# A change to a kernel

A Trainium2 kernel in raw Bass. Each change is traced through the code before it is run; then its result is given, and at the end why.

## The inputs

From the reference program:

~~~python
D_MODEL = 1024
BATCH = 1
SEQ = 256
DEPTH = 1
ATTN_HEADS = 8
ATTN_HEAD_DIM = 64
ATTN_WIDTH = ATTN_HEADS * ATTN_HEAD_DIM
MOBA_BLOCK = 256
MOBA_TOP_K = 3
Q_BLOCK = 128
MLSTM_HEADS = 4
MLSTM_HEAD_DIM = 128
MLSTM_WIDTH = MLSTM_HEADS * MLSTM_HEAD_DIM
MLSTM_CHUNK = 128
CONV_WIDTH = 4
FFN_HIDDEN = -(-8 * D_MODEL // (3 * 256)) * 256
NORM_EPS = 1e-6
IN_SPLITS = (ATTN_WIDTH, ATTN_WIDTH, ATTN_WIDTH,
             MLSTM_WIDTH, MLSTM_WIDTH, MLSTM_WIDTH, MLSTM_WIDTH,
             MLSTM_HEADS, MLSTM_HEADS, D_MODEL, D_MODEL)
IN_WIDTH = sum(IN_SPLITS)
kernel_name = 'hybrid_moba_mlstm_swiglu'
_drawn_inputs = setup_inputs
def setup_inputs(seed: int = 0) -> dict:
    key = jax.random.key(seed)
    ks = jax.random.split(key, 16)
    f32 = jnp.float32
    nrm = lambda k, shp: jax.random.normal(k, shp, f32)
    return {
        'x': nrm(ks[0], (BATCH, SEQ, D_MODEL)),
        'mix_norm_g': 1.0 + 0.02 * nrm(ks[1], (DEPTH, D_MODEL)),
        'w_in': nrm(ks[2], (DEPTH, D_MODEL, IN_WIDTH)) * D_MODEL ** -0.5,
        'conv_qk': nrm(ks[3], (DEPTH, CONV_WIDTH, 2 * MLSTM_WIDTH)) * CONV_WIDTH ** -0.5,
        'b_igate': 0.1 * nrm(ks[4], (DEPTH, MLSTM_HEADS)),
        'b_fgate': jnp.linspace(3.0, 6.0, MLSTM_HEADS, dtype=f32)[None, :] + 0.1 * nrm(ks[5], (DEPTH, MLSTM_HEADS)),
        'mlstm_norm_g': 1.0 + 0.02 * nrm(ks[6], (DEPTH, MLSTM_WIDTH)),
        'w_out_attn': nrm(ks[7], (DEPTH, ATTN_WIDTH, D_MODEL)) * ATTN_WIDTH ** -0.5,
        'w_out_mlstm': nrm(ks[8], (DEPTH, MLSTM_WIDTH, D_MODEL)) * MLSTM_WIDTH ** -0.5,
        'w_o': nrm(ks[9], (DEPTH, D_MODEL, D_MODEL)) * D_MODEL ** -0.5,
        'ffn_norm_g': 1.0 + 0.02 * nrm(ks[10], (DEPTH, D_MODEL)),
        'w_ffn_gate': nrm(ks[11], (DEPTH, D_MODEL, FFN_HIDDEN)) * D_MODEL ** -0.5,
        'w_ffn_up': nrm(ks[12], (DEPTH, D_MODEL, FFN_HIDDEN)) * D_MODEL ** -0.5,
        'w_ffn_down': nrm(ks[13], (DEPTH, FFN_HIDDEN, D_MODEL)) * FFN_HIDDEN ** -0.5,
        'final_norm_g': 1.0 + 0.02 * nrm(ks[14], (D_MODEL,)),
    }
def setup_inputs(seed=0):
    import zlib
    import numpy as np
    out = dict(_drawn_inputs(seed))
    spreads = {}
    factors = {'mix_norm_g': 2.738,
     'b_igate': 64.0,
     'mlstm_norm_g': 5.43,
     'ffn_norm_g': 4.402,
     'final_norm_g': 8.265}
    for name, (base, spread) in spreads.items():
        noise = np.random.default_rng([zlib.crc32(name.encode()), seed]).standard_normal(out[name].shape)
        drawn = base * np.exp(spread * noise) if base else spread * noise
        out[name] = jnp.asarray(drawn.astype(out[name].dtype))
    for name, factor in factors.items():
        out[name] = (out[name] * factor).astype(out[name].dtype)
    return out
~~~

## The kernel

This version passes the check below. Parts that the changes do not touch are left out, as marked.

~~~python
from contextlib import ExitStack
import concourse.bass as bass
from concourse import mybir
ALU = mybir.AluOpType
ACT = mybir.ActivationFunctionType
F32 = mybir.dt.float32
F32R = mybir.dt.float32r
BF16 = mybir.dt.bfloat16
P = 128
S = 256
T = S // P
D = 1024
KT = D // P
H_A, D_A = 8, 64
H_M, D_M = 4, 128
# ... lines 16 to 27 left out
CH = 2048
RAW = 3
RING = 6
BLOCKS = [Q_M, K_M, Q_A, K_A, V_A, V_M, O_M, G_A, G_A + 512, G_M, G_M + 512]
FEATURE_MAJOR = 4
GATES = 7
NB = len(BLOCKS)
C_OUT = 2 * NB
# ... lines 36 to 43 stand in the diff
WARM = 23
# ... lines 45 to 82 stand in the diff
    out_d = out[0].rearrange("(t p) n -> p t n", p=P)
    w_in_k = w_in[0].rearrange("(k p) n -> p k n", p=P)
    wo_k = w_o[0].rearrange("(k p) n -> p k n", p=P)
    woa_k = w_out_attn[0].rearrange("(k p) n -> p k n", p=P)
    wom_k = w_out_mlstm[0].rearrange("(k p) n -> p k n", p=P)
    gate_k = w_ffn_gate[0].rearrange("(k p) n -> p k n", p=P)
    up_k = w_ffn_up[0].rearrange("(k p) n -> p k n", p=P)
    down_k = w_ffn_down[0].rearrange("(k p) n -> p k n", p=P)
    with ExitStack() as ctx:
# ... lines 92 to 96 left out
        w_hi = sb("w_hi", [P, RING, CH], F32R)
        w_lo = sb("w_lo", [P, RING, CH], F32R)
        hT = sb("hT", [P, KT, 2, S], F32R)
        hT_hi, hT_lo = hT[:, :, 0, :], hT[:, :, 1, :]
        yT_hi = sb("yT_hi", [P, 8, S], F32R)
        yT_lo = sb("yT_lo", [P, 8, S], F32R)
        x_sb = sb("x_sb", [P, T * D])
        region_a = sb("region_a", [P, T * D])
        region_b = sb("region_b", [P, T * D])
# ... lines 106 to 115 left out
        hS = nc.alloc_sbuf_tensor_at("hS", [P, 2, 4, 512], F32R, offset=at_w_ml)
        assert nc.sbuf_base - at_w_ml == 2 * 4 * 512 * 4 and at_w_ml - at_v_att == CH * 4
        hid_n = sb("hid_n", [P, 512])
# ... lines 119 to 143 left out
        gate0, up0, gate1, up1 = (region_a[:, 512 * n:512 * (n + 1)] for n in range(4))
# ... lines 145 to 166 left out
        pa = ctx.enter_context(nc.psum_tensor("pa", [P, 4, 512], F32))
# ... lines 168 to 170 left out
        def pT_of(p):
            if p % 2 == 0:
                return pT
            return (region_a, region_b)[p // 2][:, 0:768].rearrange("p (e n) -> p e n", e=2)
# ... lines 175 to 177 left out
                return pa[:, 0:2, 2 * n:3 * n]
            return pa[:, (3, 0, 1)[h], 0:2 * n].rearrange("p (t n) -> p t n", t=T)
# ... lines 180 to 193 stand in the diff
        gain_loaded = sem("gain_loaded")
        gain_turned = sem("gain_turned")
# ... lines 196 to 206 left out
        chunk_loaded = [sem(f"chunk_loaded{s}") for s in range(RAW + 1)]
        hi_ready = sem("hi_ready")
        lo_ready = sem("lo_ready")
        chunk_used = sem("chunk_used")
# ... lines 211 to 226 left out
        normed = sem("normed")
# ... lines 228 to 287 left out
        plain_silu = sem("plain_silu")
        plain_prod = sem("plain_prod")
        plain_turned = sem("plain_turned")
        plain_hi_set = sem("plain_hi_set")
        plain_lo_set = sem("plain_lo_set")
        h_copied = sem("h_copied")
        h_summed = sem("h_summed")
        hS_hi_set = sem("hS_hi_set")
        hS_lo_set = sem("hS_lo_set")
        w_summed = sem("w_summed")
        part_kept = sem("part_kept")
        part_added = sem("part_added")
        set_silu = sem("set_silu")
        set_prod = sem("set_prod")
        set_turned = sem("set_turned")
        set_hi_set = sem("set_hi_set")
        set_lo_set = sem("set_lo_set")
# ... lines 305 to 316 left out
        def chunk_source(c):
            if c < C_OUT:
                b, h = divmod(c, 2)
# ... lines 320 to 322 left out
            if c < C_WO:
                m, n = divmod(c - C_OUT, 2)
                return (woa_k, wom_k)[m][:, :, 512 * n:512 * (n + 1)]
# ... lines 326 to 345 stand in the diff
        @block.sync
        def _(sp):
            def load(c, src):
                if c >= RAW:
                    sp.wait_ge(lo_ready, c - RAW + 1)
                if c == RAW:
                    sp.wait_ge(first_half_lo, 1)
                if c == 0:
                    sp.dma_start(as_source(w_raw[:, 0, 0:CH // 2], src), src[:, 0:2]).then_inc(first_half_loaded, 16)
                    sp.dma_start(as_source(w_raw[:, 0, CH // 2:CH], src), src[:, 2:4]).then_inc(chunk_loaded[0], 16)
                else:
                    sp.dma_start(as_source(w_raw[:, c % RAW, :], src), src).then_inc(chunk_loaded[c % RAW], 16)
            sp.dma_start(x_t[:, 0], x_d[:, 0]).then_inc(x_loaded[0], 16)
            sp.dma_start(x_t[:, 1], x_d[:, 1]).then_inc(x_loaded[1], 16)
            for c in range(C_FFN + 4):
                load(c, chunk_source(c))
                if c == 1:
                    with nc.allow_non_contiguous_dma(reason="four biases"):
                        sp.dma_start(b_if[:, 0:1], b_igate.rearrange("a h -> h a")).then_inc(bif_loaded, 16)
                        sp.dma_start(b_if[:, 1:2], b_fgate.rearrange("a h -> h a")).then_inc(bif_loaded, 16)
                    with nc.allow_non_contiguous_dma(reason="eight gate columns"):
                        sp.dma_start(wif_raw, w_in_k[:, :, I_M:I_M + 2 * H_M]).then_inc(wif_loaded, 16)
                if c == 25:
                    sp.wait_ge(prob_turned, H_A // 2)
                    sp.dma_start(x_sb[:, :].rearrange("p (t n) -> p t n", t=T), x_d).then_inc(x_reloaded, 16)
                    sp.wait_ge(pv_done, H_A // 2)
                    sp.dma_start(gain_ffn, ffn_norm_g[0:1, :].to_broadcast([P, D])).then_inc(gain_ffn_loaded, 16)
# ... lines 373 to 402 stand in the diff
            sp.wait_ge(stored, 16 * 4)
        @block.gpsimd
        def _(pool):
# ... lines 406 to 446 left out
            for lo in (0, 256):
                part = alibi[:, :, lo:lo + 128]
# ... lines 449 to 452 left out
            for lo in (0, 256):
                part = wm[:, :, lo:lo + 128]
# ... lines 455 to 474 left out
        def _(act):
# ... lines 476 to 523 left out
            def softmax_exp(p):
                act.wait_ge(nsmax_set, p + 1)
                for e in range(2):
                    for lo, hi, q in ((0, 128, 0), (128, 384, 1)):
                        n = 4 * p + 2 * e + q
                        part = prob[:, p % 2, e, lo:hi]
# ... lines 530 to 583 left out
            for c in range(C_OUT):
# ... lines 585 to 596 left out
                if c == 5:
# ... lines 598 to 608 left out
                    for n in range(4):
                        act.wait_ge(conv_step, 6 * (n + 1))
                        nc.scalar.activation(qk_m[:, 2 * n:2 * n + 2, :], qk_m[:, 2 * n:2 * n + 2, :],
                                             ACT.Silu).then_inc(silu_done, 1)
# ... lines 613 to 645 left out
                elif c == 7:
                    copy_rest(7)
                    act.wait_ge(exp_m_done, 1)
                    nc.scalar.activation(e_rows[0:H_M, :], row_e, ACT.Copy).then_inc(erow_hi_set, 1)
# ... lines 650 to 668 left out
            split_hi(C_FFN + 1)
# ... lines 670 to 672 left out
            split_hi(C_FFN + 2)
            turn_hi(6, 0, (pa[:, 0, :], pa[:, 1, :]))
            square(3, 0, x2_ready, 3)
            split_hi(C_FFN + 3)
            act.wait_ge(x2_ready, 4)
            act.wait_ge(sumsq_done, 3)
# ... lines 679 to 751 stand in the diff
                    act.wait_ge(x3_squares, n)
                nc.scalar.activation(o_sb[:, 0:cols.stop - cols.start], x_t[:, n // 2, cols], ACT.Square, scale=D ** -0.5,
                                     accum_out=sumsq[:, 8 + n:9 + n]).then_inc(x3_squares, 1)
            def out_scale(t, h, ready, gain_parts):
                act.wait_ge(gained[2 * t + h], gain_parts)
                act.wait_ge(rstd_done, 5 + t)
                nc.scalar.activation(rb_t[:, t, HALVES[h]], rb_t[:, t, HALVES[h]], ACT.Copy, scale=rstd[:, 4 + t:5 + t]
# ... lines 759 to 773 left out
        def _(dve):
# ... lines 775 to 779 left out
            def split_lo(c):
                dve.wait_ge(hi_ready, c + 1)
                nc.vector.tensor_tensor(w_lo[:, slot_of(c), :], w_raw[:, c % RAW, :],
                                        w_hi[:, slot_of(c), :].bitcast(F32), ALU.subtract).then_inc(lo_ready, 1)
            def turn_lo(e, t, banks):
                for b, bank in enumerate(banks):
                    dve.wait_ge(hT_hi_set, 2 * e + b + 1)
                    part = (slice(None), slice(4 * b, 4 * b + 4), slice(t * P, (t + 1) * P))
                    nc.vector.tensor_tensor(hT_lo[part], bank.rearrange("p (k n) -> p k n", k=4),
                                            hT_hi[part].bitcast(F32), ALU.subtract).then_inc(hT_lo_set, 1)
# ... lines 790 to 812 left out
            def score_w(h):
# ... lines 814 to 816 left out
                nc.vector.scalar_tensor_tensor(out=wm[:, h, :], in0=pa[:, h, 0:384], scalar=D_M ** -0.5,
                                               in1=wm[:, h, :], op0=ALU.mult, op1=ALU.mult).then_inc(w_ready, 1)
# ... lines 819 to 834 left out
            def prob_scale(p):
                dve.wait_ge(exp_done, p + 1)
                link(nc.vector.reciprocal(sinv[:, 4 * p:4 * p + 4], ssum[:, 4 * p:4 * p + 4]))
                for e in range(2):
                    for lo, hi, q in ((0, 128, 0), (128, 384, 1)):
                        n = 4 * p + 2 * e + q
                        part = prob[:, p % 2, e, lo:hi]
# ... lines 842 to 854 left out
            def head_out(h):
# ... lines 856 to 866 left out
                for t in range(T):
                    part = o_t[:, t, h * D_M:(h + 1) * D_M]
# ... lines 869 to 879 left out
            def merge(t, n):
# ... lines 881 to 887 left out
                part = (slice(None), t, slice(512 * n, 512 * (n + 1)))
# ... lines 889 to 962 left out
            for c in range(C_OUT):
# ... lines 964 to 1033 left out
                if c == 20:
                    dve.wait_ge(lnr_set, 1)
                    dve.wait_ge(var_set, H_M)
                    for h in range(H_M):
                        for t in range(T):
                            part = o_t[:, t, h * D_M:(h + 1) * D_M]
# ... lines 1040 to 1044 left out
                if c == 3:
                    dve.wait_ge(cols_turned, 1)
                    nc.vector.tensor_scalar(rcol[:, 0:8], pa[:, 0, 0:8], -1.0, None, ALU.mult).then_inc(rcol_set, 1)
# ... lines 1048 to 1086 left out
            residual(1, 0, pp[:, 2, :], chunk_used, C_WO + 3, x2_ready)
            residual(1, 1, pp[:, 3, :], chunk_used, C_WO + 4, x2_ready)
            dve.wait_ge(x2_ready, 4)
            dve.wait_ge(sumsq_done, 3)
            nc.vector.tensor_tensor_reduce(
                out=o_sb[:, 512:512 + D // 4], in0=x_t[:, 1, QUARTERS[3]], in1=x_t[:, 1, QUARTERS[3]], scale=1.0 / D,
                scalar=sumsq[:, 6:7], op0=ALU.mult, op1=ALU.add, accum_out=meansq[:, 3:4]).then_inc(x2_rest_square, 1)
            dve.wait_ge(x2_rest_square, 1)
            dve.wait_ge(sumsq_done, 4)
            nc.vector.scalar_tensor_tensor(out=meansq[:, 3:4], in0=sumsq[:, 7:8], scalar=EPS, in1=meansq[:, 3:4],
                                           op0=ALU.add, op1=ALU.add).then_inc(x2_meansq_set, 1)
            norm(3, gain_ffn)
            turn_lo(7, 1, (pp[:, 0, :], pp[:, 1, :]))
            dve.wait_ge(h_copied, 1)
            nc.vector.tensor_tensor(sum1, pp[:, 0, :], sum2, ALU.add).then_inc(h_summed, 1)
            nc.vector.tensor_tensor(sum3, sum4, pp[:, 0, :], ALU.subtract).then_inc(h_summed, 1)
            dve.wait_ge(h_summed, 1)
            nc.vector.tensor_tensor(sum2, sum1, sum4, ALU.subtract).then_inc(h_summed, 1)
# ... lines 1105 to 1208 stand in the diff
            nc.vector.tensor_tensor(rb_t[:, 0, HALVES[0]], x_t[:, 0, HALVES[0]], gain_fin[:, HALVES[0]], ALU.mult
                                    ).then_inc(gained[0], 1)
# ... lines 1211 to 1214 left out
            nc.vector.tensor_tensor(rb_t[:, 0, HALVES[1]], x_t[:, 0, HALVES[1]], gain_fin[:, HALVES[1]], ALU.mult
# ... lines 1216 to 1218 left out
            last = (slice(None), 1, QUARTERS[3])
            dve.wait_ge(x3_part_done, 1)
            dve.wait_ge(ffn_out_done, 5)
            nc.vector.tensor_tensor(x_t[last], pa[:, 0, 0:D // 4], x_t[last], ALU.add).then_inc(x3_done[3], 1)
            dve.wait_ge(x3_done[3], 1)
            dve.wait_ge(x3_squares, 3)
            nc.vector.tensor_tensor_reduce(
                out=o_sb[:, 512:512 + D // 4], in0=x_t[last], in1=x_t[last], scale=1.0 / D, scalar=sumsq[:, 10:11],
                op0=ALU.mult, op1=ALU.add, accum_out=meansq[:, 5:6]).then_inc(x3_rest_square, 1)
# ... lines 1228 to 1239 left out
        def _(pe):
# ... lines 1241 to 1258 left out
            def token_product(o, aT_hi, aT_lo, k, t, w, s, start, stop):
                tok = slice(t * P, (t + 1) * P)
                mm(o, aT_hi[:, k, tok], w_hi[:, s, w], start=start, stop=False)
                mm(o, aT_lo[:, k, tok], w_hi[:, s, w], start=False, stop=False)
                return mm(o, aT_hi[:, k, tok], w_lo[:, s, w], start=False, stop=stop)
            def turn(src, banks, halves):
                for b, bank in enumerate(banks):
                    pe.wait_ge(normed, halves + b + 1)
# ... lines 1267 to 1347 left out
            def pv(p):
# ... lines 1349 to 1351 left out
                if p < 2:
                    first, second = (va_first[:, 2 * p + t, :] for t in range(T))
                else:
                    first, second = (pa[:, 2, (2 * (p - 2) + t) * P:(2 * (p - 2) + t + 1) * P] for t in range(T))
# ... lines 1356 to 1456 left out
            def turn_merged(t, banks):
                for n, bank in enumerate(banks):
                    pe.wait_ge(merged, 2 * t + n + 1)
                    for k in range(4):
                        part = ra_t[:, t, 512 * n + k * P:512 * n + (k + 1) * P]
                        ins = nc.tensor.transpose(bank[:, k * P:(k + 1) * P], part, ident[:, :])
                    ins.then_inc(turned, 1)
            for m, t in ((0, 0), (0, 1), (1, 0), (1, 1)):
# ... lines 1465 to 1473 left out
                for n in range(2):
                    c = C_OUT + 2 * m + n
                    pe.wait_ge(lo_ready, c + 1)
# ... lines 1477 to 1479 left out
                    ins.then_inc((mixed, chunk_used)[t], 1)
                    if m == 1 and t == 1 and n == 0:
                        turn_merged(0, (pa[:, 0, :], pa[:, 1, :]))
            for t in range(T):
                for h in range(2):
# ... lines 1485 to 1487 left out
                    for n in range(2):
# ... lines 1489 to 1491 left out
                        pe.wait_ge(lo_ready, c + 1)
                        for k in range(4):
                            ins = token_product((pa, pp)[t][:, 2 + n, :], hT_hi, hT_lo, 4 * h + k, t,
                                                slice(512 * k, 512 * (k + 1)), slot_of(c),
                                                h == 0 and k == 0, h == 1 and k == 3)
                        if t == 1:
# ... lines 1498 to 1514 stand in the diff
                    if n == 0 and t == 0 and k == 4:
                        turn(rb_t[:, 1], (pp[:, 0, :], pp[:, 1, :]), 2)
                if t == 1:
                    ins.then_inc(chunk_used, 2)
            def plain_turn(n):
                pe.wait_ge(plain_prod, n + 1)
                for f in range(2):
                    for t in range(T):
                        ins = nc.tensor.transpose(pa[:, 3, f * S + t * P:f * S + (t + 1) * P],
                                                  hid_n[:, t * 256 + f * P:t * 256 + (f + 1) * P], ident[:, :])
                ins.then_inc(plain_turned, 1)
            def set_turn(p):
                pe.wait_ge(set_prod, 2 * p + 2)
                for f in range(4):
                    for t, part in enumerate((gate0, gate1)):
# ... lines 1530 to 1546 stand in the diff
                for k in range(4):
                    w = slice(512 * k, 512 * (k + 1))
                    mm(o, a_hi[:, k, :], w_hi[:, s, w], start=(start and k == 0), stop=False, skip_group_check=True)
                    mm(o, a_lo[:, k, :], w_hi[:, s, w], start=False, stop=False, skip_group_check=True)
                    ins = mm(o, a_hi[:, k, :], w_lo[:, s, w], start=False, stop=(k == 3), skip_group_check=True)
                ins.then_inc(chunk_used, 1)
            def quarter(t, h):
# ... lines 1554 to 1611 stand in the diff
_INS = ['x', 'mix_norm_g', 'w_in', 'conv_qk', 'b_igate', 'b_fgate', 'mlstm_norm_g', 'w_out_attn',
        'w_out_mlstm', 'w_o', 'ffn_norm_g', 'w_ffn_gate', 'w_ffn_up', 'w_ffn_down', 'final_norm_g']
# ... lines 1614 to 1626 left out
~~~

## The check

Each version is built for the chip and then run in the instruction-level simulator with its race detector on. The run must end, and the outputs must be finite and agree with the reference within bounds. A version can fail by a data race, a semaphore race, a deadlock, NaN or inf, wrong values, a read of memory that it has not written, or a refusal by the build. The simulator fills memory that was never written with NaN and refuses most reads of bytes that still belong to an earlier tile.

## Change 1, to the kernel above

~~~diff
--- before.py
+++ after.py
@@ -36,8 +36,7 @@
 C_WO = C_OUT + 4
 C_FFN = C_WO + 4
 SETS = 3
-PLAIN = 2 + SETS
-FORMS = ("B11", "T1", "dA", "T2", "B22", "dB", "T3", "B21", "dN", "T4", "NG", "NU")
+PLAIN = 5
 SUMS = ("T1", "T2", "T3", "T4")
 QUARTERS = tuple(slice(D // 4 * n, D // 4 * (n + 1)) for n in range(4))
 HALVES = (slice(0, D // 2), slice(D // 2, D))
@@ -45,38 +44,53 @@
 AHEAD = 4
 def slot_of(c):
     return c % RING
-def forms_of(p):
-    if p == SETS:
-        return ("dA", "dB", "dN")
-    return tuple(n for n in FORMS if p or n != "dB")
 def places():
-    at, c = {}, C_FFN + 4
-    for p in range(SETS + 1):
-        for name in forms_of(p):
-            at[p, name] = c
-            c += 1
-    return at
+    names = [("NG", 0), ("NU", 0), ("NG", 1), ("NU", 1), ("dN", 0), ("NG", 2), ("NU", 2)]
+    for p in range(SETS):
+        names += [(n, p) for n in ("T1", "B11", "B22", "T2")] + [("dB", p - 1) if p else ("dN", 1)]
+        names += [("T3", p), ("B21", p)]
+        if p + 1 < SETS:
+            names += [("dN", p + 2), ("T4", p), ("NG", p + 3), ("NU", p + 3), ("dA", p)]
+        else:
+            names += [("T4", p), ("dN", p + 2), ("dA", p), ("dB", p)]
+    return {name: C_FFN + n for n, name in enumerate(names)}
+AT = places()
+C_SETS = C_FFN + 4
+def lo_place(name, p):
+    return 2 * AT[name, p]
+def sum_place(name, p):
+    return 2 * AT[name, p] - 3
+def sum_count(name, p):
+    return 4 * p + SUMS.index(name) + 1
+SUM_AHEAD = {AT[n, p] - 1: (n, p) for n, p in AT if n in SUMS}
+FORM = {c: form for form, c in AT.items()}
 def landings():
-    n = [(C_FFN + 4 - r + RAW - 1) // RAW for r in range(RAW)] + [0]
+    last = [max(c for c in range(C_SETS) if c % RAW == r) for r in range(RAW)]
+    free = [(2 * c, "lo", c + 1) for c in last] + [(2 * C_FFN, "normed", 4)]
+    value = [c // RAW + 1 for c in last] + [0]
     where = {}
-    a, b, c, d = 1, 2, 3, 0
-    for p in range(SETS + 1):
-        for name, buf in (("B11", a), ("B12", b), ("B22", c), ("dA", d), ("dB", a), ("B21", d), ("dN", b),
-                          ("NG", a), ("NU", c)):
-            if p == SETS and name not in ("dA", "dB", "dN") or p == 0 and name == "dB":
-                continue
-            if p == SETS:
-                buf = {"dA": a, "dB": b, "dN": c}[name]
-            n[buf] += 1
-            where[p, name] = (buf, 16 * n[buf])
-        a, b, c, d = d, b, a, c
+    def place(name, p, *uses):
+        buf = min(range(RAW + 1), key=lambda n: free[n][0])
+        value[buf] += 1
+        where[name, p] = (buf, 16 * value[buf], *free[buf][1:])
+        free[buf] = max((sum_place(n, p), "sum", sum_count(n, p)) if n in SUMS and made else
+                        (lo_place(n, p), "lo", AT[n, p] + 1) for n, made in uses)
+    for c in range(C_SETS, C_FFN + len(AT)):
+        name, p = FORM[c]
+        if name == "T1":
+            place("B11", p, ("T1", True), ("B11", False))
+            place("B12", p, ("T3", True))
+            place("B22", p, ("T3", False))
+        elif name == "B21":
+            place(name, p, ("T4", True), (name, False))
+        elif name not in SUMS + ("B11", "B22"):
+            place(name, p, (name, False))
     return where
-AT = places()
 LANDED = landings()
 def set_column(p):
-    return 512 + 768 * p
+    return 768 + 768 * p
 def plain_column(n):
-    return 256 * n if n < 2 else 1024 + 768 * (n - 2)
+    return 256 * n if n < 3 else 1280 + 768 * (n - 3)
 def build(nc, x, mix_norm_g, w_in, conv_qk, b_igate, b_fgate, mlstm_norm_g, w_out_attn,
           w_out_mlstm, w_o, ffn_norm_g, w_ffn_gate, w_ffn_up, w_ffn_down, final_norm_g, out):
     x_d = x[0].rearrange("(t p) n -> p t n", p=P)
@@ -180,14 +194,17 @@
         va_first = pa[:, :, 384:512]
         def raw_of(buf):
             return w_raw3[:, :] if buf == RAW else w_raw[:, buf, :]
-        def form_raw(p, name):
+        def form_raw(name, p):
             if name in ("T1", "T2", "T4"):
                 return region_b[:, :]
-            return raw_of(LANDED[p, "B22" if name == "T3" else name][0])
+            return raw_of(LANDED["B22" if name == "T3" else name, p][0])
         def plain_banks(n):
             return (pp if n == 1 else pa)[:, 2:4, :]
+        def plain_columns(n, name):
+            first = slot_of(AT["NG", n]) < slot_of(AT["NU", n])
+            return slice(0, 256) if first == (name == "NG") else slice(256, 512)
         def plain_yT(n):
-            return 0 if n == 0 else 4
+            return 4 + 2 * (n % 2)
         def conv_in(ft):
             return pp[:, ft, 0:S] if ft < 4 else k_in[:, ft - 4, :]
         x_loaded = [sem(f"x_loaded{t}") for t in range(T)]
@@ -326,20 +343,14 @@
             if c < C_FFN:
                 h, n = divmod(c - C_WO, 2)
                 return wo_k[:, 4 * h:4 * h + 4, 512 * n:512 * (n + 1)]
-            n, r = divmod(c - C_FFN, 2)
-            return (gate_k, up_k)[r][:, :, plain_column(n):plain_column(n) + 256]
-        def set_source(p, name):
+            return ffn_source(*FORM[c])
+        def ffn_source(name, p):
             if name in ("B11", "B12", "B21", "B22"):
                 half = slice(0, 4) if name in ("B11", "B12") else slice(4, 8)
                 return (gate_k if name in ("B11", "B21") else up_k)[:, half, set_column(p):set_column(p) + 512]
             if name in ("NG", "NU"):
-                return (gate_k if name == "NG" else up_k)[:, :, plain_column(p + 2):plain_column(p + 2) + 256]
-            if name == "dN":
-                row = plain_column(p + 1)
-            elif p == 0:
-                row = plain_column(0)
-            else:
-                row = set_column(p - 1) + (256 if name == "dB" else 0)
+                return (gate_k if name == "NG" else up_k)[:, :, plain_column(p):plain_column(p) + 256]
+            row = plain_column(p) if name == "dN" else set_column(p) + (256 if name == "dB" else 0)
             return down_k[:, row // P:row // P + 2, :]
         def as_source(ap, src):
             return ap.rearrange("p (k n) -> p k n", n=src.shape[-1])
@@ -373,30 +384,10 @@
                     sp.wait_ge(num_done, H_M)
                     sp.dma_start(gain_fin, final_norm_g.rearrange("(a n) -> a n", a=1).to_broadcast([P, D])
                                  ).then_inc(gain_fin_loaded, 16)
-            def load_form(p, name, done, value):
-                buf = LANDED[p, name][0]
-                src = set_source(p, name)
-                sp.wait_ge(done, value)
+            for (name, p), (buf, value, freed, count) in LANDED.items():
+                src = ffn_source(name, p)
+                sp.wait_ge({"lo": lo_ready, "sum": w_summed, "normed": normed}[freed], count)
                 sp.dma_start(as_source(raw_of(buf), src), src).then_inc(chunk_loaded[buf], 16)
-            for p in range(SETS):
-                if p == 0:
-                    load_form(p, "B11", lo_ready, C_FFN + 2)
-                    load_form(p, "B12", lo_ready, C_FFN + 3)
-                    load_form(p, "B22", normed, 4)
-                    load_form(p, "dA", lo_ready, C_FFN + 4)
-                else:
-                    load_form(p, "B11", w_summed, 4 * p)
-                    load_form(p, "B12", lo_ready, AT[p - 1, "dN"] + 1)
-                    load_form(p, "B22", lo_ready, AT[p - 1, "NG"] + 1)
-                    load_form(p, "dA", lo_ready, AT[p - 1, "NU"] + 1)
-                    load_form(p, "dB", lo_ready, AT[p, "B11"] + 1)
-                load_form(p, "B21", lo_ready, AT[p, "dA"] + 1)
-                load_form(p, "dN", w_summed, 4 * p + 3)
-                load_form(p, "NG", lo_ready, AT[p, "dB" if p else "B11"] + 1)
-                load_form(p, "NU", lo_ready, AT[p, "T3"] + 1)
-            load_form(SETS, "dA", w_summed, 4 * SETS)
-            load_form(SETS, "dB", lo_ready, AT[SETS - 1, "dN"] + 1)
-            load_form(SETS, "dN", lo_ready, AT[SETS - 1, "NG"] + 1)
             for ready, t, h in ((out00_ready, 0, 0), (out01_ready, 0, 1), (out11_ready, 1, 1)):
                 sp.wait_ge(ready, 1)
                 sp.dma_start(out_d[:, t, HALVES[h]], rb_t[:, t, HALVES[h]]).then_inc(stored, 16)
@@ -679,73 +670,71 @@
             nc.scalar.activation(o_sb[:, 0:D // 4], x_t[:, 1, QUARTERS[2]], ACT.Square, scale=D ** -0.5,
                                  accum_out=sumsq[:, 7:8]).then_inc(sumsq_done, 1)
             turn_hi(7, 1, (pp[:, 0, :], pp[:, 1, :]))
-            def form_hi(p, name):
-                c = AT[p, name]
+            def form_hi(c):
+                name, p = FORM[c]
                 if name in SUMS:
-                    act.wait_ge(w_summed, 4 * p + SUMS.index(name) + 1)
+                    act.wait_ge(w_summed, sum_count(name, p))
                 else:
-                    act.wait_ge(chunk_loaded[LANDED[p, name][0]], LANDED[p, name][1])
+                    act.wait_ge(chunk_loaded[LANDED[name, p][0]], LANDED[name, p][1])
                 act.wait_ge(chunk_used, c - RING + 1)
-                nc.scalar.activation(w_hi[:, slot_of(c), :], form_raw(p, name), ACT.Copy).then_inc(hi_ready, 1)
-            def plain_gate(n, used):
-                act.wait_ge(chunk_used, used)
-                nc.scalar.activation(hid_n[:, :].rearrange("p (t n) -> p t n", t=T), plain_banks(n)[:, :, 0:256],
-                                     ACT.Silu).then_inc(plain_silu, 1)
+                nc.scalar.activation(w_hi[:, slot_of(c), :], form_raw(name, p), ACT.Copy).then_inc(hi_ready, 1)
+            def plain_gate(n):
+                act.wait_ge(chunk_used, AT["NU", n] + 1)
+                nc.scalar.activation(hid_n[:, :].rearrange("p (t n) -> p t n", t=T),
+                                     plain_banks(n)[:, :, plain_columns(n, "NG")], ACT.Silu).then_inc(plain_silu, 1)
             def plain_hi(n):
                 act.wait_ge(plain_turned, n + 1)
                 f = plain_yT(n)
                 nc.scalar.activation(yT_hi[:, f:f + 2, :], pa[:, 3, :].rearrange("p (f n) -> p f n", f=2), ACT.Copy
                                      ).then_inc(plain_hi_set, 1)
-            def keep(part, bank, used):
-                act.wait_ge(chunk_used, used)
+            def keep(part, bank, name, p):
+                act.wait_ge(chunk_used, AT[name, p] + 1)
                 nc.scalar.activation(part, pa[:, bank, :], ACT.Copy).then_inc(part_kept, 1)
             nc.scalar.activation(sum4, pa[:, 0, :], ACT.Copy)
             act.wait_ge(hT_lo_set, 16)
             nc.scalar.activation(sum2, pp[:, 1, :], ACT.Copy).then_inc(h_copied, 1)
-            form_hi(0, "B11")
+            form_hi(C_SETS)
             act.wait_ge(h_summed, 4)
             nc.scalar.activation(hS[:, 0, :, :].rearrange("p f n -> p (f n)"), region_a[:, :], ACT.Copy
                                  ).then_inc(hS_hi_set, 1)
-            plain_gate(0, C_FFN + 2)
-            form_hi(0, "T1")
-            plain_hi(0)
-            form_hi(0, "dA")
-            form_hi(0, "T2")
-            plain_gate(1, C_FFN + 4)
-            form_hi(0, "B22")
-            form_hi(0, "T3")
-            following = {c - RING: form for form, c in AT.items()}
-            for p in range(SETS):
-                for name in forms_of(p):
-                    c = AT[p, name]
-                    if name == "B11":
-                        if p == 0:
-                            act.wait_ge(hS_lo_set, 1)
-                        keep(gate0, 0, c + 1)
-                    elif name == "T1":
-                        keep(up1, 1, c + 1)
-                    elif name == "T2":
-                        keep(up0, 0, c + 1)
-                    elif name == "T3":
-                        plain_hi(p + 1)
-                    elif name == "T4":
-                        act.wait_ge(chunk_used, c + 1)
-                        nc.scalar.activation(gate1, pa[:, 0, :], ACT.Silu).then_inc(set_silu, 1)
-                    elif name == "NG":
-                        act.wait_ge(set_turned, p + 1)
+            for c in range(C_FFN + 1, C_FFN + len(AT)):
+                name, p = FORM[c]
+                if name == "NG":
+                    continue
+                if name == "NU":
+                    if p == 1:
+                        plain_hi(0)
+                    elif p > 2:
+                        act.wait_ge(set_turned, p - 2)
                         nc.scalar.activation(yT_hi[:, 0:4, :],
                                              pa[:, 0:2, :].rearrange("p b (f n) -> p (b f) n", f=2), ACT.Copy
                                              ).then_inc(set_hi_set, 1)
-                    elif name == "NU":
-                        plain_gate(p + 2, c + 1)
-                        if c - 1 in following:
-                            form_hi(*following[c - 1])
-                    if name != "NG" and c in following:
-                        form_hi(*following[c])
-                    if name == "B21":
-                        act.wait_ge(part_added, 3 * p + 3)
-                        nc.scalar.activation(gate0, gate0, ACT.Silu).then_inc(set_silu, 1)
-            plain_hi(PLAIN - 1)
+                    plain_gate(p)
+                    if c + RING - 1 in FORM:
+                        form_hi(c + RING - 1)
+                elif name == "T1":
+                    if p == 0:
+                        act.wait_ge(hS_lo_set, 1)
+                    keep(up1, 1, name, p)
+                elif name == "B11":
+                    keep(gate0, 0, name, p)
+                elif name == "B22":
+                    plain_hi(p + 2)
+                elif name == "T2":
+                    keep(up0, 0, name, p)
+                elif name == "T4":
+                    act.wait_ge(chunk_used, c + 1)
+                    nc.scalar.activation(gate1, pa[:, 0, :], ACT.Silu).then_inc(set_silu, 1)
+                elif name == "dN" and p == 0:
+                    plain_hi(1)
+                if c + RING in FORM:
+                    form_hi(c + RING)
+                if name == "B21":
+                    act.wait_ge(part_added, 3 * p + 3)
+                    nc.scalar.activation(gate0, gate0, ACT.Silu).then_inc(set_silu, 1)
+            act.wait_ge(set_turned, SETS)
+            nc.scalar.activation(yT_hi[:, 0:4, :], pa[:, 0:2, :].rearrange("p b (f n) -> p (b f) n", f=2), ACT.Copy
+                                 ).then_inc(set_hi_set, 1)
             def out_square(n, ready, cols):
                 act.wait_ge(ready, 1)
                 if n:
@@ -1105,104 +1094,82 @@
             dve.wait_ge(h_summed, 3)
             nc.vector.tensor_tensor(sum4, pa[:, 1, :], sum2, ALU.subtract).then_inc(h_summed, 1)
             split_lo(C_FFN + 3)
-            def form_lo(p, name):
-                c = AT[p, name]
-                dve.wait_ge(hi_ready, c + 1)
-                nc.vector.tensor_tensor(w_lo[:, slot_of(c), :], form_raw(p, name),
-                                        w_hi[:, slot_of(c), :].bitcast(F32), ALU.subtract).then_inc(lo_ready, 1)
-            def form_sum(p, name):
+            def form_sum(name, p):
                 first, second = {"T1": ("B12", "B11"), "T2": ("B22", "T1"), "T3": ("B22", "B12"),
                                  "T4": ("B21", "T2")}[name]
-                dve.wait_ge(chunk_loaded[LANDED[p, first][0]], LANDED[p, first][1])
+                dve.wait_ge(chunk_loaded[LANDED[first, p][0]], LANDED[first, p][1])
                 if name == "T1":
-                    dve.wait_ge(chunk_loaded[LANDED[p, "B11"][0]], LANDED[p, "B11"][1])
+                    dve.wait_ge(chunk_loaded[LANDED[second, p][0]], LANDED[second, p][1])
                     if p:
-                        dve.wait_ge(lo_ready, AT[p - 1, "T4"] + 1)
-                elif name == "T2":
-                    dve.wait_ge(w_summed, 4 * p + 1)
-                    dve.wait_ge(lo_ready, AT[p, "T1"] + 1)
+                        dve.wait_ge(lo_ready, AT["T4", p - 1] + 1)
                 elif name == "T3":
-                    dve.wait_ge(lo_ready, AT[p, "B22"] + 1)
+                    dve.wait_ge(lo_ready, AT["B22", p] + 1)
+                    dve.wait_ge(w_summed, sum_count("T2", p))
                 else:
-                    dve.wait_ge(w_summed, 4 * p + 2)
-                    dve.wait_ge(lo_ready, AT[p, "T2"] + 1)
-                with_ = region_b[:, :] if second in SUMS else raw_of(LANDED[p, second][0])
-                nc.vector.tensor_tensor(form_raw(p, name), raw_of(LANDED[p, first][0]), with_, ALU.subtract
+                    dve.wait_ge(w_summed, sum_count(second, p))
+                    dve.wait_ge(lo_ready, AT[second, p] + 1)
+                with_ = region_b[:, :] if second in SUMS else raw_of(LANDED[second, p][0])
+                nc.vector.tensor_tensor(form_raw(name, p), raw_of(LANDED[first, p][0]), with_, ALU.subtract
                                         ).then_inc(w_summed, 1)
+            def form_lo(c):
+                if c in SUM_AHEAD:
+                    form_sum(*SUM_AHEAD[c])
+                dve.wait_ge(hi_ready, c + 1)
+                nc.vector.tensor_tensor(w_lo[:, slot_of(c), :], form_raw(*FORM[c]),
+                                        w_hi[:, slot_of(c), :].bitcast(F32), ALU.subtract).then_inc(lo_ready, 1)
             def plain_product(n):
                 dve.wait_ge(plain_silu, n + 1)
                 hid = hid_n[:, :].rearrange("p (t n) -> p t n", t=T)
-                nc.vector.tensor_tensor(hid, plain_banks(n)[:, :, 256:512], hid, ALU.mult).then_inc(plain_prod, 1)
+                nc.vector.tensor_tensor(hid, plain_banks(n)[:, :, plain_columns(n, "NU")], hid, ALU.mult).then_inc(plain_prod, 1)
             def plain_lo(n):
                 dve.wait_ge(plain_hi_set, n + 1)
                 f = plain_yT(n)
                 nc.vector.tensor_tensor(yT_lo[:, f:f + 2, :], pa[:, 3, :].rearrange("p (f n) -> p f n", f=2),
                                         yT_hi[:, f:f + 2, :].bitcast(F32), ALU.subtract).then_inc(plain_lo_set, 1)
-            def add_part(part, bank, used, kept):
-                dve.wait_ge(chunk_used, used)
+            def set_lo(p):
+                dve.wait_ge(set_hi_set, p + 1)
+                nc.vector.tensor_tensor(yT_lo[:, 0:4, :], pa[:, 0:2, :].rearrange("p b (f n) -> p (b f) n", f=2),
+                                        yT_hi[:, 0:4, :].bitcast(F32), ALU.subtract).then_inc(set_lo_set, 1)
+            def add_part(part, bank, c, kept):
+                dve.wait_ge(chunk_used, c + 1)
                 dve.wait_ge(part_kept, kept)
                 nc.vector.tensor_tensor(part, pa[:, bank, :], part, ALU.add).then_inc(part_added, 1)
-            form_sum(0, "T1")
-            form_lo(0, "B11")
-            plain_product(0)
-            form_lo(0, "T1")
-            plain_lo(0)
+            form_lo(C_SETS)
             dve.wait_ge(hS_hi_set, 1)
             nc.vector.tensor_tensor(hS[:, 1, :, :].rearrange("p f n -> p (f n)"), region_a[:, :],
                                     hS[:, 0, :, :].rearrange("p f n -> p (f n)").bitcast(F32), ALU.subtract
                                     ).then_inc(hS_lo_set, 1)
-            form_sum(0, "T2")
-            form_lo(0, "dA")
-            plain_product(1)
-            form_lo(0, "T2")
-            form_lo(0, "B22")
-            form_sum(0, "T3")
-            form_lo(0, "T3")
-            following = {c - RING: form for form, c in AT.items()}
-            def next_lo(c):
-                if c not in following:
-                    return
-                p, name = following[c]
-                form_lo(p, name)
-                if name == "T1":
-                    form_sum(p, "T2")
+            for c in range(C_FFN + 1, C_FFN + len(AT)):
+                name, p = FORM[c]
+                if name == "NG":
+                    continue
+                if name == "NU":
+                    if p == 1:
+                        plain_lo(0)
+                    elif p > 2:
+                        set_lo(p - 3)
+                    plain_product(p)
+                    if c + RING - 1 in FORM:
+                        form_lo(c + RING - 1)
+                elif name == "dN" and p == 0:
+                    plain_lo(1)
                 elif name == "B22":
-                    form_sum(p, "T3")
+                    plain_lo(p + 2)
+                elif name == "T3":
+                    add_part(up0, 1, AT["B22", p], 3 * p + 3)
+                    add_part(up1, 0, c, 3 * p + 1)
                 elif name == "B21":
-                    form_sum(p, "T4")
-            for p in range(SETS):
-                for name in forms_of(p):
-                    c = AT[p, name]
-                    if name == "B22":
-                        add_part(up0, 1, c + 1, 3 * p + 3)
-                        if p == 0:
-                            form_sum(1, "T1")
-                    elif name == "dB" and p + 1 < SETS:
-                        form_sum(p + 1, "T1")
-                    elif name == "T3":
-                        plain_lo(p + 1)
-                        add_part(up1, 0, c + 1, 3 * p + 2)
-                    elif name == "B21":
-                        add_part(gate0, 1, c + 1, 3 * p + 1)
-                    elif name == "dN":
-                        dve.wait_ge(set_silu, 2 * p + 1)
-                        dve.wait_ge(part_added, 3 * p + 1)
-                        nc.vector.tensor_tensor(gate0, gate0, up0, ALU.mult).then_inc(set_prod, 1)
-                    elif name == "T4":
-                        dve.wait_ge(set_silu, 2 * p + 2)
-                        dve.wait_ge(part_added, 3 * p + 2)
-                        nc.vector.tensor_tensor(gate1, gate1, up1, ALU.mult).then_inc(set_prod, 1)
-                    elif name == "NG":
-                        dve.wait_ge(set_hi_set, p + 1)
-                        nc.vector.tensor_tensor(yT_lo[:, 0:4, :],
-                                                pa[:, 0:2, :].rearrange("p b (f n) -> p (b f) n", f=2),
-                                                yT_hi[:, 0:4, :].bitcast(F32), ALU.subtract).then_inc(set_lo_set, 1)
-                    elif name == "NU":
-                        plain_product(p + 2)
-                        next_lo(c - 1)
-                    if name != "NG":
-                        next_lo(c)
-            plain_lo(PLAIN - 1)
+                    add_part(gate0, 2, c, 3 * p + 2)
+                elif name == "T4":
+                    dve.wait_ge(set_silu, 2 * p + 1)
+                    dve.wait_ge(part_added, 3 * p + 1)
+                    nc.vector.tensor_tensor(gate0, gate0, up0, ALU.mult).then_inc(set_prod, 1)
+                    dve.wait_ge(set_silu, 2 * p + 2)
+                    dve.wait_ge(part_added, 3 * p + 2)
+                    nc.vector.tensor_tensor(gate1, gate1, up1, ALU.mult).then_inc(set_prod, 1)
+                if c + RING in FORM:
+                    form_lo(c + RING)
+            set_lo(SETS - 1)
             dve.wait_ge(gain_fin_loaded, 16)
             residual(0, 0, pp[:, 0, :], ffn_out_done, 1, x3_done[0])
             dve.wait_ge(x3_done[0], 1)
@@ -1498,17 +1465,20 @@
                             ins.then_inc(chunk_used, 1)
                         elif h == 1:
                             ins.then_inc(wo_half, 1)
-            def plain(n, c, t):
+            def plain(n, t):
                 tok = slice(t * P, (t + 1) * P)
-                s = slot_of(c)
+                c = AT["NG", n]
+                low, high = sorted((slot_of(c), slot_of(c + 1)))
                 if n == 0:
                     pe.wait_ge(hT_lo_set, 14 + 2 * t)
-                elif n > 2:
+                elif t == 0 and n > 2:
+                    pe.wait_ge(part_added, 3 * (n - 2))
+                elif t == 1 and n > 1:
                     pe.wait_ge(plain_lo_set, n)
                 pe.wait_ge(lo_ready, c + 2)
                 o = plain_banks(n)[:, t, :]
                 for k in range(KT):
-                    w = (slice(None), slice(s, s + 2), slice(256 * k, 256 * (k + 1)))
+                    w = (slice(None), slice(low, high + 1, high - low), slice(256 * k, 256 * (k + 1)))
                     mm(o, hT_hi[:, k, tok], w_hi[w], start=(k == 0), stop=False)
                     mm(o, hT_lo[:, k, tok], w_hi[w], start=False, stop=False)
                     ins = mm(o, hT_hi[:, k, tok], w_lo[w], start=False, stop=(k == KT - 1))
@@ -1530,17 +1500,27 @@
                         ins = nc.tensor.transpose(pa[:, f // 2, (f % 2) * S + t * P:(f % 2) * S + (t + 1) * P],
                                                   part[:, f * P:(f + 1) * P], ident[:, :])
                 ins.then_inc(set_turned, 1)
-            def down(c, y, start=False):
+            def down(name, p, tiles=(0, 1)):
+                c = AT[name, p]
+                y = {"dA": 0, "dB": 2, "dN": plain_yT(p)}[name]
+                if name == "dN":
+                    pe.wait_ge(plain_lo_set, p + 1)
+                    if p == 0:
+                        pe.wait_ge(plain_prod, 2)
+                        pe.wait_ge(h_summed, 4)
+                else:
+                    pe.wait_ge(set_lo_set, p + 1)
                 pe.wait_ge(lo_ready, c + 1)
-                for t in range(T):
+                for t in tiles:
                     for k in range(2):
                         for n in range(2):
                             ins = token_product(pp[:, 2 * t + n, :], yT_hi, yT_lo, y + k, t,
                                                 slice(1024 * k + 512 * n, 1024 * k + 512 * (n + 1)), slot_of(c),
-                                                start and k == 0, False)
-                ins.then_inc(chunk_used, 1)
-            def product(p, name, bank, a_hi, a_lo, start):
-                c = AT[p, name]
+                                                name == "dN" and p == 0 and k == 0, False)
+                if 1 in tiles:
+                    ins.then_inc(chunk_used, 1)
+            def product(name, p, bank, a_hi, a_lo, start):
+                c = AT[name, p]
                 s = slot_of(c)
                 pe.wait_ge(lo_ready, c + 1)
                 o = pa[:, bank, :]
@@ -1554,58 +1534,57 @@
                 return tuple(part[:, 4 * h:4 * h + 4, t * P:(t + 1) * P] for part in (hT_hi, hT_lo))
             def summed(n):
                 return tuple(hS[:, r, n, :].rearrange("p (k n) -> p k n", k=4) for r in range(2))
-            plain(0, C_FFN, 0)
-            plain(0, C_FFN, 1)
-            plain(1, C_FFN + 2, 0)
+            plain(0, 0)
+            plain(0, 1)
+            plain(1, 0)
             plain_turn(0)
-            plain(1, C_FFN + 2, 1)
+            plain(1, 1)
+            down("dN", 0)
+            plain_turn(1)
+            plain(2, 0)
+            plain(2, 1)
             for p in range(SETS):
-                if p == 0:
-                    pe.wait_ge(h_summed, 4)
-                else:
-                    pe.wait_ge(set_lo_set, p)
-                product(p, "B11", 0, *quarter(0, 0), True)
                 if p == 0:
                     pe.wait_ge(hS_lo_set, 1)
                 else:
-                    pe.wait_ge(part_added, 3 * p)
-                product(p, "T1", 1, *summed(0), True)
+                    pe.wait_ge(set_lo_set, p)
+                product("T1", p, 1, *summed(0), True)
+                product("B11", p, 0, *quarter(0, 0), True)
+                plain_turn(p + 2)
+                pe.wait_ge(part_kept, 3 * p + 1)
+                product("B22", p, 1, *summed(2), False)
+                pe.wait_ge(part_kept, 3 * p + 2)
+                product("T2", p, 0, *summed(1), False)
                 if p == 0:
-                    pe.wait_ge(plain_lo_set, 1)
-                    pe.wait_ge(plain_prod, 2)
-                down(AT[p, "dA"], 0, p == 0)
-                pe.wait_ge(part_kept, 3 * p + 1)
-                product(p, "T2", 0, *summed(1), False)
-                pe.wait_ge(part_kept, 3 * p + 2)
-                product(p, "B22", 1, *summed(2), False)
-                if p:
-                    down(AT[p, "dB"], 2)
+                    down("dN", 1)
+                else:
+                    down("dB", p - 1)
                 pe.wait_ge(part_kept, 3 * p + 3)
-                product(p, "T3", 0, *summed(3), False)
-                plain_turn(p + 1)
-                pe.wait_ge(part_added, 3 * p + 1)
-                product(p, "B21", 1, *quarter(0, 1), True)
-                pe.wait_ge(plain_lo_set, p + 2)
-                down(AT[p, "dN"], 4)
+                product("T3", p, 0, *summed(3), False)
+                product("B21", p, 2, *quarter(0, 1), True)
+                if p + 1 < SETS:
+                    down("dN", p + 2)
                 pe.wait_ge(part_added, 3 * p + 2)
-                product(p, "T4", 0, *quarter(1, 1), False)
-                plain(p + 2, AT[p, "NG"], 0)
-                set_turn(p)
-                plain(p + 2, AT[p, "NG"], 1)
-            pe.wait_ge(set_lo_set, SETS)
-            down(AT[SETS, "dA"], 0)
-            plain_turn(PLAIN - 1)
-            down(AT[SETS, "dB"], 2)
-            c = AT[SETS, "dN"]
+                product("T4", p, 0, *quarter(1, 1), False)
+                if p + 1 < SETS:
+                    plain(p + 3, 0)
+                    set_turn(p)
+                    plain(p + 3, 1)
+                    down("dA", p)
+                else:
+                    down("dN", p + 2, (0,))
+                    set_turn(p)
+                    down("dN", p + 2, (1,))
+                    down("dA", p)
+            c = AT["dB", SETS - 1]
             pe.wait_ge(lo_ready, c + 1)
-            pe.wait_ge(plain_lo_set, PLAIN)
             for t in range(T):
                 for o, start, cols in ((pp[:, 2 * t, :], False, HALVES[0]), (pp[:, 2 * t + 1, :], False, HALVES[1])
                                        ) if t == 0 else (
                         (pp[:, 2, :], False, HALVES[0]), (pp[:, 3, 0:256], False, QUARTERS[2]),
-                        (pa[:, 0, 0:256], True, QUARTERS[3])):
+                        (pa[:, 2, 0:256], True, QUARTERS[3])):
                     for k in range(2):
-                        ins = token_product(o, yT_hi, yT_lo, 4 + k, t,
+                        ins = token_product(o, yT_hi, yT_lo, 2 + k, t,
                                             slice(1024 * k + cols.start, 1024 * k + cols.stop), slot_of(c),
                                             start and k == 0, k == 1)
                     ins.then_inc(ffn_out_done, 1)
~~~

### Trace

1. Hunks in order.
 - Constants: `places()` gives every chunk from `C_FFN` up a place; `landings()` maps each load to a raw buffer, a `chunk_loaded` value and a freeing wait; columns are shifted.
 - Naming helpers: `form_raw`, `plain_columns`, `plain_yT`.
 - SP: one loop over `LANDED`, waiting on `lo_ready`, `w_summed` or `normed`.
 - ACT: `form_hi(c)` and a loop from `C_FFN + 1` (`w_hi`, `hi_ready`).
 - DVE: `form_sum`, `form_lo`, `set_lo`, and the same loop (`w_lo`, `lo_ready`).
 - PE: `plain` with a strided slot pair, `down`, `product`, a new order, B21 in bank 2, and the last quarter in `pa[:, 2, 0:256]`.

2. Places. `NB` is 11, so `C_OUT` = 22, `C_WO` = 26, `C_FFN` = 30, `C_SETS` = 34. The order is NG0 30, NU0 31, NG1 32, NU1 33, dN0 34, NG2 35, NU2 36, T1 37, B11 38, B22 39, T2 40, dN1 41, T3 42, B21 43, dN2 44, T4 45, NG3 46, NU3 47, dA0 48. Set 1 starts at 49 and set 2 at 61, with T4 68, dN4 69, dA2 70, dB2 71. Plain columns 0, 256, 512, 1280, 2048 and set columns 768, 1536, 2304 (512 wide) cover 0 to 2816 once, which is `FFN_HIDDEN`.

3. Does PE consume in chunk order? `plain(0)`, `plain(1)`, `down("dN", 0)`, `plain(2)`, then T1, B11, B22, T2, dN1 or dB, T3, B21, dN, T4, plain, dA. This agrees with the places, and the split dN4 increments only when `1 in tiles`. For NG2 and NU2, slots 5 and 0 give `slice(0, 6, 5)`, and `plain_columns(2, "NG")` is 256:512, which matches the swapped order. Closed.

4. Landings. The last raw chunks are 33, 31, 32 for buffers 0, 1, 2, with values 12, 11, 11. Then dN0 goes to buffer 3 (`normed` 4), NG2 to buffer 1 (`lo_ready` 32, value 192), NU2 to buffer 2 (33), B11 to buffer 0 (34), B12 to buffer 3 (35), and B22 to buffer 1 (`lo_ready` 36, value 208). B22's freeing count assumes that the low half of chunk 35 has been made. Each freeing count rests on every chunk incrementing `lo_ready` once.

5. Is every chunk from 34 on split exactly once on ACT? Up front stands only `form_hi(C_SETS)`, chunk 34; the earlier `split_hi` calls end at `C_FFN + 3` = 33. The loop is `for c in range(C_FFN + 1, ...)`. At c = 31 (NU0) it runs `form_hi(c + RING - 1)` = 36, then `form_hi(c + RING)` = 37. c = 32 is NG and continues. c = 33 gives 38 and 39; c = 34 gives 40; c = 35 continues; c = 36 gives 41 and 42; the last is c = 65, giving 71. Chunk 35 would need c = 29 or an up-front call. None is printed, so NG2 is never split.

6. Does DVE make up for it? Its up-front call is `form_lo(C_SETS)`, also 34, and its loop likewise gives 36, 37 at c = 31. Chunk 35 is missing there as well. The removed code ran six forms, 34 to 39, around the front; the new code puts 36 to 39 in the loop and leaves 35 nowhere.

7. Semaphore values. After chunks 0 to 33 `hi_ready` is 34, and chunk 34 makes 35. `form_hi(36)` makes 36, while `form_lo(36)` has `dve.wait_ge(hi_ready, c + 1)` = 37. Is that an immediate hang? `form_lo(36)` first runs the T1 sum, since `SUM_AHEAD[36]` is T1: B11 needs `lo_ready` 34 and B12 needs 35, both reached. ACT's `form_hi(37)` then passes `w_summed` 1 and raises `hi_ready` to 37. DVE proceeds one step late, so there is no hang here.

8. A middle trip with this lag. `form_lo(39)` makes T2 after `lo_ready` 38 (reached by `form_lo(38)`), then waits for `hi_ready` 40. `form_hi(40)` needs `plain_turned` 2 and `chunk_used` 35, which PE supplies after dN0. `plain(2, 0)` waits for `lo_ready` 37, which is reached, and reads slot 5, still holding chunk 29, instead of NG2. `form_lo(42)` waits for 43, supplied by `form_hi(43)` after T1 on PE. `form_lo(48)` needs B12 of set 1, loaded after `lo_ready` 47, which `form_lo(47)` reaches. These steps advance, though plain block 2 is already wrong.

9. The last trip. ACT's forms number 71 in all: 0 to 71 without 35. At c = 65 `form_hi(71)` raises `hi_ready` to 71, its final value. DVE at c = 65 runs `form_lo(71)`, which waits for `hi_ready` 72. No later instruction increments it. DVE never reaches `add_part` of T3 (c = 66), so `part_added` stays short; PE stops before T4 and ACT at B21's `act.wait_ge(part_added, 9)`. If anything stopped the engines earlier, it would be the same missing count.

10. Can something be reported sooner? The NG2 load into buffer 1 has no reader, and B22's load to the same buffer has `lo_ready` 36 as its only explicit wait. The Trainium skill's DMA page says that two DMAs on one engine or queue are not ordered in their writes. Whether the detector distinguishes two loads from one issuing queue is not shown.

11. Remaining place: the last quarter. PE writes `pa[:, 2, 0:256]`, but DVE still reads `pa[:, 0, 0:D // 4]` after `ffn_out_done` 5. Bank 0 then holds the transposed hidden of set 2: finite but wrong, if the run ever got there. The bank 2 write itself is ordered behind B21's reader by `part_added`, which T4 waits on.

12. Weighing. The missing chunk 35 leaves `hi_ready` one short on every schedule, so `form_lo(71)` waits for ever at the latest. The pair of loads into buffer 1 is the rival, met earlier but dependent on how the detector treats one queue. The stale slot 5 and the wrong bank would show only in a run that ends. The forecast is a hang.

Verdict before the run: it deadlocks (chance of passing: 2 in 100).

### Result

The version deadlocked.

~~~text
DeadlockException: Deadlock detected!
simulate(): machine quiescent with 14 timeline(s) still parked — deadlock:
  Core 0: DVE is stuck at I-1373 (TensorTensor, kernel.py:1118): hi_ready (Sem119) is 71 and must be >= 72. Everything found on this core that adds to it has run; DVE I-779 (TensorCopy, kernel.py:926) is the last in program order.
  Core 0: PL is stuck at I-258 (TensorTensor, kernel.py:457): x3_meansq_set0 (Sem228) is 0 and must be >= 1. ACT I-731 (Activation, kernel.py:753) would add 1, but comes 7 instructions after I-719, where ACT is stuck.
  Core 0: SP is stuck at I-191 (DMACopy, kernel.py:393): out00_ready (Sem234) is 0 and must be >= 1. ACT I-740 (Activation, kernel.py:747) would
~~~

## Trying a fix

Steps 5, 6 and 9 found it: `hi_ready` is 71 and DVE needs 72, because chunk 35 is split on neither engine. Both up-front calls need a `C_SETS + 1` partner. Step 11's stale bank 0 read also moves to bank 2, where PE now writes.

~~~diff
--- before.py
+++ after.py
@@ -695,4 +695,5 @@
             nc.scalar.activation(sum2, pp[:, 1, :], ACT.Copy).then_inc(h_copied, 1)
             form_hi(C_SETS)
+            form_hi(C_SETS + 1)
             act.wait_ge(h_summed, 4)
             nc.scalar.activation(hS[:, 0, :, :].rearrange("p f n -> p (f n)"), region_a[:, :], ACT.Copy
@@ -1136,4 +1137,5 @@
                 nc.vector.tensor_tensor(part, pa[:, bank, :], part, ALU.add).then_inc(part_added, 1)
             form_lo(C_SETS)
+            form_lo(C_SETS + 1)
             dve.wait_ge(hS_hi_set, 1)
             nc.vector.tensor_tensor(hS[:, 1, :, :].rearrange("p f n -> p (f n)"), region_a[:, :],
@@ -1187,5 +1189,5 @@
             dve.wait_ge(x3_part_done, 1)
             dve.wait_ge(ffn_out_done, 5)
-            nc.vector.tensor_tensor(x_t[last], pa[:, 0, 0:D // 4], x_t[last], ALU.add).then_inc(x3_done[3], 1)
+            nc.vector.tensor_tensor(x_t[last], pa[:, 2, 0:D // 4], x_t[last], ALU.add).then_inc(x3_done[3], 1)
             dve.wait_ge(x3_done[3], 1)
             dve.wait_ge(x3_squares, 3)
~~~

Chunks 34 to 71 are now each split once, so `hi_ready` and `lo_ready` can reach 72. Chunk 35 needs `chunk_used` 30 and NG2's load after `lo_ready` 32, neither of which depends on the new calls. B22's load into buffer 1 now follows both readers of NG2. The last quarter is read where it is written. The remaining risk is an ordering fault that the hang hid, or one resting on left-out lines; a pass is likely. Chance of passing: 86 in 100.

The patched version passed the check.

The pass bears out the first two hunks: chunk 35 is now split on ACT and DVE, so the fault is cured. No run tested the bank hunk alone; PE's operand could have gone back to bank 0 instead. The patched version was not run on a chip. In the patched version both `hS` splits and `plain_gate(0)` stand behind NG2's load. By the code, putting the calls after the `hS` splits would also serve, though no run tried it.

## Why change 1 failed

The rule is from the code: a wait above the total of all increments never ends. Before the change, separate calls for places 34 to 39 around the front left no gap before the loop's first place. A chip would hang as well; the Trainium skill's page on debugging hangs lists unsatisfiable semaphore waits as a cause.

The trace in hindsight. Steps 5 and 9 decided it.

Step 4's "Each freeing count rests on every chunk incrementing `lo_ready` once" is too wide: dN0's load is freed by `normed` 4.

Step 11 is false where the bank 2 write is "ordered behind B21's reader by `part_added`, which T4 waits on". T4 waits for 3 * 2 + 2 = 8, while the add that reads B21's bank is the ninth. The order comes through `set_turn`, whose wait on `set_prod` 6 follows `set_silu` and so `part_added` 9.

The second fault of step 11, DVE reading bank 0 against PE's bank 2, was real in the code, though no run showed it; the patched version reads `pa[:, 2, 0:D // 4]`. Step 10's unread NG2 load was not reported as a race; in the patched version chunk 35's split waits for that load, and B22's load waits for that split.

Step 9's "ACT's forms number 71 in all" is false: the message names a DVE TensorCopy (line 926) among the instructions that add to `hi_ready`, so not every increment is ACT's, though the total of 71 stands. The increments for chunks 0 to 33, which steps 7 and 9 count, stand mostly in left-out lines; the message's 71 confirms them.

To carry over. When a prefetch loop that runs a fixed distance ahead is rewritten around irregular places, list every chunk index that the front and the loop make, and compare the total with the largest count waited for.
